# A change to a kernel

A Trainium2 kernel in Tile for eight cores. Each change is traced through the code before it is run; then its result is given, and at the end why.

## The inputs

From the reference program:

~~~python
D_MODEL = 1024
BATCH = 1
SEQ = 1024
DEPTH = 1
GRID_W = 64
N_MEM = 256
HEAD_DIM = 64
NA_HEADS = 6
NA_WIDTH = NA_HEADS * HEAD_DIM
NA_WIN_ROWS = 8
NA_WIN_COLS = 16
RW_HEADS = 6
RW_WIDTH = RW_HEADS * HEAD_DIM
DECAY_LORA = 64
AAA_LORA = 64
GATE_LORA = 128
MEM_HEADS = 4
MEM_WIDTH = MEM_HEADS * HEAD_DIM
N_BRANCH = 3
N_EXPERTS = 16
EC_CAPACITY = 2
EXPERT_FF = 2 * D_MODEL
RMS_EPS = 1e-6
GN_EPS = 64e-5
IN_WIDTHS = (NA_WIDTH, NA_WIDTH, NA_WIDTH, RW_WIDTH, RW_WIDTH, RW_WIDTH, DECAY_LORA, AAA_LORA, GATE_LORA, MEM_WIDTH, D_MODEL, D_MODEL, D_MODEL)
D_IN = sum(IN_WIDTHS)
kernel_name = 'hybrid_na_rwkv7_mem_ecmoe_encoder'
~~~

The reference program's inputs, by name, type and shape, before any split over the cores:

~~~text
x: bfloat16 [1, 1024, 1024]
mem: bfloat16 [1, 256, 1024]
norm_mix_g: bfloat16 [1, 1024]
norm_mem_g: bfloat16 [1, 1024]
w_in: bfloat16 [1, 1024, 5888]
na_rpb: bfloat16 [1, 6, 15, 31]
rw_mu_rkv: bfloat16 [1, 2, 3, 384]
rw_mu_w: bfloat16 [1, 2, 64]
rw_mu_a: bfloat16 [1, 2, 64]
rw_w0: bfloat16 [1, 2, 384]
rw_w2: bfloat16 [1, 2, 64, 384]
rw_a0: bfloat16 [1, 2, 384]
rw_a2: bfloat16 [1, 2, 64, 384]
rw_k_k: bfloat16 [1, 384]
rw_k_a: bfloat16 [1, 384]
rw_r_k: bfloat16 [1, 6, 64]
rw_g2: bfloat16 [1, 128, 384]
rw_ln_g: bfloat16 [1, 384]
rw_ln_b: bfloat16 [1, 384]
w_mem_kv: bfloat16 [1, 1024, 512]
w_branch_na: bfloat16 [1, 384, 1024]
w_branch_rw: bfloat16 [1, 384, 1024]
w_branch_mem: bfloat16 [1, 256, 1024]
w_out: bfloat16 [1, 1024, 1024]
norm_ffn_g: bfloat16 [1, 1024]
w_router: bfloat16 [1, 1024, 16]
w_exp_gate: bfloat16 [1, 16, 1024, 2048]
w_exp_up: bfloat16 [1, 16, 1024, 2048]
w_exp_down: bfloat16 [1, 16, 2048, 1024]
norm_final_g: bfloat16 [1024]
~~~

## The kernel

This version passes the check below. Parts that the changes do not touch are left out, as marked.

~~~python
import contextlib
import math
import concourse.bass as bass
from concourse import mybir
from concourse.kernels.custom_comms.mesh import (
    tile_mesh_allgather_device,
    tile_mesh_alltoall_device,
    tile_mesh_reducescatter_device,
)
BF = mybir.dt.bfloat16
F16 = mybir.dt.float16
F32 = mybir.dt.float32
AF = mybir.ActivationFunctionType
OP = mybir.AluOpType
AX = mybir.AxisListType
DUMP = None
GROUPS = [list(range(8))]
NEG = -1e30
EC = math.exp(-0.5)
def input_shard_spec():
    e = (None, ("core_a", "core_b", "hbm"), None, None)
    return {"w_exp_gate": e, "w_exp_up": e, "w_exp_down": e}
def kernel(tc, ins, outs):
    nc = tc.nc
    V, S, G, T = nc.vector, nc.scalar, nc.gpsimd, nc.tensor
    out = outs[0]
    I = {k: (v[0] if len(v.shape) > 1 else v[:]) for k, v in ins.items()}
    pid = nc.partition_id()
    hd = pid % 6
    ds = bass.ds
    def mm(o, l, r, start=True, stop=True, **kw):
        return T.matmul(o, lhsT=l, rhs=r, start=start, stop=stop, **kw)
    rr = [0.0, 0.0]
    def evac(o, i):
        a = rr[0] + 0.48 <= rr[1] + 0.6
        rr[1 - a] += 0.48 if a else 0.6
        if a:
            S.activation(o, i, AF.Copy)
        else:
            V.tensor_copy(o, i)
    def dump(n, ap):
        if DUMP is not None:
            DUMP(n, ap)
    with contextlib.ExitStack() as top:
        cp = top.enter_context(tc.tile_pool(name="const", bufs=1))
        pp = top.enter_context(tc.tile_pool(name="persist", bufs=1))
        front = contextlib.ExitStack()
        rwst = contextlib.ExitStack()
        mp = front.enter_context(tc.tile_pool(name="merge", bufs=1))
        bp = front.enter_context(tc.tile_pool(name="regB", bufs=1))
        gp = front.enter_context(tc.tile_pool(name="gatew", bufs=2))
        tl = front.enter_context(tc.tile_pool(name="tmpl", bufs=2))
        fp = rwst.enter_context(tc.tile_pool(name="rw", bufs=1, side="right"))
        ap = rwst.enter_context(tc.tile_pool(name="regA", bufs=1, side="right"))
        tp = rwst.enter_context(tc.tile_pool(name="tmp", bufs=2, side="right"))
        ps = top.enter_context(tc.tile_pool(name="psum", bufs=2, space=bass.MemoryType.PSUM))
        def psum(tag, shape, dt=F32, bufs=None):
            return ps.tile(shape, dt, name=tag, tag=tag, bufs=bufs)
        ld = nc.sync
        X = pp.tile([128, 8, 1024], BF, name="X", tag="X")
# ... lines 61 to 63 left out
        gcols = cp.tile([128, 3, 8], BF, name="gcols")
        ld.dma_start(out=gcols[:, 0, :], in_=I["norm_mix_g"].rearrange("(i p) -> p i", p=128))
        WQ = fp.tile([128, 8, 640], BF, name="WQ", tag="C")
        wv = I["w_in"].rearrange("(i p) c -> p i c", p=128)
# ... lines 68 to 71 left out
        mu = cp.tile([128, 6], BF, name="mu")
# ... lines 73 to 75 left out
        for part, c, src in (
            (0, 4, I["rw_mu_w"]), (64, 4, I["rw_mu_a"]),
            (0, 0, mur[:, 0, hs]), (64, 0, mur[:, 1, hs]), (64, 2, mur[:, 2, hs]),
        ):
            ld.dma_start(out=mu[part : part + 64, c : c + 2], in_=src.rearrange("d x -> x d"))
        wa = cp.tile([128, 2, 128], BF, name="wa")
        G.memset(wa[:], 0.0)
        wab = cp.tile([1, 2, 128], BF, name="wab")
# ... lines 84 to 87 left out
        rows = cp.tile([128, 5, 64], BF, name="rows")
        for j, src in enumerate((I["rw_k_k"][hs], I["rw_k_a"][hs], I["rw_r_k"].rearrange("h d -> (h d)")[hs], I["rw_ln_g"][hs], I["rw_ln_b"][hs])):
            ld.dma_start(out=rows[:, j, :], in_=src.partition_broadcast(128))
        g2 = cp.tile([128, 64], BF, name="g2")
        ld.dma_start(out=g2[:], in_=I["rw_g2"][:, hs])
        for j, n in ((1, "norm_mem_g"), (2, "norm_ffn_g")):
            ld.dma_start(out=gcols[:, j, :], in_=I[n].rearrange("(i p) -> p i", p=128))
        Rt = fp.tile([15, 128], BF, name="Rt")
        G.memset(Rt[:], 0.0)
        ld.dma_start(out=Rt[:, 48:79], in_=I["na_rpb"][ds(hd, 1), :, :].rearrange("h a b -> (h a) b"))
        Rd = nc.dram_tensor("rpb_skew", [15, 8192], BF)
        ld.dma_start(
            out=Rd[:, :].rearrange("a (w j) -> a w j", j=128), in_=Rt[:].unsqueeze(1).broadcast_to([15, 64, 128])
        )
        BT = fp.tile([128, 15, 64], BF, name="BT")
        skew = Rd[:, 63 : 63 + 8128].rearrange("a (w x) -> w a x", x=127)
        ld.dma_start(out=BT[0:64, :, :], in_=skew[:, :, 0:64])
        ld.dma_start(out=BT[64:128, 1:15, :], in_=skew[:, 0:14, 0:64])
        BI = fp.tile([128, 8, 64], BF, name="BI")
        ld.dma_start(out=BI[0:64, :, :], in_=skew[:, 3:11, 0:64])
        ld.dma_start(out=BI[64:128, :, :], in_=skew[:, 3:11, 0:64])
        G.memset(BT[64:128, 0:1, :], 0.0)
        ME = mp.tile([128, 2, 1024], BF, name="ME", tag="ME")
        WM = gp.tile([128, 8, 512], BF, name="WM", tag="gw")
        WMQ = gp.tile([128, 8, 256], BF, name="WMQ", tag="gw")
        ld.dma_start(out=ME[:], in_=I["mem"].rearrange("(i p) d -> p i d", p=128))
        ld.dma_start(out=WM[:], in_=I["w_mem_kv"].rearrange("(i p) c -> p i c", p=128))
        ld.dma_start(out=WMQ[:], in_=wv[:, :, 2560:2816])
        gfin = cp.tile([128, 1024], BF, name="gfin")
        wr = cp.tile([128, 8, 16], BF, name="wr")
        def tri(name, dt, base, cm, step):
            t = cp.tile([128, 128], dt, name=name)
            G.memset(t[:], 1.0)
            G.affine_select(out=t[:], in_=t[:], compare_op=OP.is_ge, fill=0.0, base=base, pattern=[[step, 128]], channel_multiplier=cm)
            return t
# ... lines 123 to 126 left out
        ident = cp.tile([128, 128], F32, name="ident")
        V.tensor_tensor(out=ident[:], in0=U0[:], in1=L0[:], op=OP.mult)
        idh = cp.tile([128, 128], F16, name="idh")
        V.tensor_copy(idh[:], ident[:])
        idb = cp.tile([128, 128], BF, name="idb")
        V.tensor_copy(idb[:], ident[:])
        mlo = cp.tile([128, 2], F32, name="mlo")
# ... lines 134 to 136 left out
        mlos = cp.tile([128, 2], F32, name="mlos")
        V.tensor_scalar(out=mlos[:], in0=mlo[:], scalar1=-EC, scalar2=None, op0=OP.mult)
        Lm = cp.tile([128, 4, 128], F32, name="Lm")
        for j, (m, c) in enumerate(((U0, 0), (L0, 1), (U1, 0), (L1, 1))):
            V.tensor_scalar(out=Lm[:, j, :], in0=m[:], scalar1=mlo[:, c : c + 1], scalar2=-EC, op0=OP.subtract, op1=OP.mult)
        masks = cp.tile([128, 2, 512], BF, name="masks")
# ... lines 143 to 145 left out
        mab = cp.tile([128, 2, 128], BF, name="mab")
        V.tensor_scalar(out=mab[:, 0, :], in0=L1[:], scalar1=-1.0, scalar2=None, op0=OP.mult)
        V.tensor_scalar(out=mab[:, 1, :], in0=U1[:], scalar1=-1.0, scalar2=None, op0=OP.mult)
        u1b = cp.tile([128, 128], BF, name="u1b")
        V.tensor_copy(u1b[:], U1[:])
        idn = cp.tile([128, 128], BF, name="idn")
        V.tensor_scalar(out=idn[:], in0=ident[:], scalar1=-1.0, scalar2=None, op0=OP.mult)
        onesb = cp.tile([128, 128], BF, name="onesb")
        G.memset(onesb[:], 1.0)
        onesf = cp.tile([128, 128], F32, name="onesf")
        G.memset(onesf[:], 1.0)
        mhalf = cp.tile([128, 16], F32, name="mhalf")
        G.memset(mhalf[:], -0.5)
        iot = cp.tile([128, 128], F16, name="iot")
        G.iota(iot[:], pattern=[[1, 128]], base=0, channel_multiplier=0, allow_small_or_imprecise_dtypes=True)
        kc = cp.tile([128, 8], F32, name="kc")
        G.iota(kc[:], pattern=[[-128, 8]], base=896, channel_multiplier=0, allow_small_or_imprecise_dtypes=True)
        muf = cp.tile([128, 2, 6], F32, name="muf")
        V.tensor_copy(muf[:, 0, :], mu[:])
        V.tensor_scalar(out=muf[:, 1, :], in0=mu[:], scalar1=-1.0, scalar2=1.0, op0=OP.mult, op1=OP.add)
        gcf = cp.tile([128, 3, 8], F32, name="gcf")
        V.tensor_copy(gcf[:, 0, :], gcols[:, 0, :])
        V.tensor_copy(gcf[:, 1:3, :], gcols[:, 1:3, :])
        omka = cp.tile([128, 64], F16, name="omka")
        V.tensor_scalar(out=omka[:], in0=rows[:, 1, :], scalar1=-1.0, scalar2=1.0, op0=OP.mult, op1=OP.add)
        NM = cp.tile([128, 64], BF, name="NM")
        G.memset(NM[:], 0.0)
        for h0 in (0, 64):
# ... lines 174 to 176 left out
            G.affine_select(out=a, in_=a, compare_op=OP.is_ge, fill=NEG, base=-9, pattern=[[-1, 48]], channel_multiplier=1)
        def na_bias():
            for t, n in ((BT, 15), (BI, 8)):
                V.tensor_tensor(out=t[:], in0=t[:], in1=NM[:].unsqueeze(1).broadcast_to([128, n, 64]), op=OP.add)
        def rstd_of(ss, n):
            r = tl.tile([128, n], F32, name="rstd")
            V.tensor_scalar(out=r[:], in0=ss, scalar1=1.0 / 1024, scalar2=1e-6, op0=OP.mult, op1=OP.add)
            G.tensor_tensor(out=r[:], in0=r[:], in1=mhalf[:, 0:1], op=OP.pow)
            return r
        def norm_tile(src, dst):
            ss = tl.tile([128, 1], F32, name="ss")
            jk = tl.tile([128, 1024], BF, name="junk")
            S.activation(jk[:], src, AF.Square, accum_out=ss[:])
            r = rstd_of(ss[:], 1)
            V.tensor_scalar(out=dst, in0=src, scalar1=r[:], scalar2=None, op0=OP.mult)
        hT = bp.tile([128, 8, 1024], F16, name="hT", offset=0)
        HX = ap.tile([128, 8, 1024], F16, name="HX", offset=0)
        ss8 = fp.tile([128, 8], F32, name="ss8")
        rs8 = fp.tile([128, 8], F32, name="rs8")
        for q in range(2):
            qs = slice(q * 4, q * 4 + 4)
            for i in range(q * 4, q * 4 + 4):
                jk = tl.tile([128, 1024], BF, name="junk")
# ... lines 200 to 216 left out
        xO = pp.tile([128, 1024], BF, name="xO")
        G.tensor_copy(xO[:], X[:, ds(pid, 1), :].rearrange("p a b -> p (a b)"))
        hO = mp.tile([128, 8, 128], F16, name="hO")
        G.tensor_copy(hO[:], hT[:, :, ds(pid * 128, 128)])
        na_bias()
        def proj(c0):
            halves = []
            for h in range(2):
                p = psum("mm", [128, 512], bufs=4)
                for dt in range(8):
                    mm(p[:], WQ[:, dt, c0 : c0 + 128], hT[:, dt, h * 512 : h * 512 + 512], dt == 0, dt == 7)
                halves.append(p)
            return halves
        def mixed(c0, rows_, mc, name):
            lo, hi = rows_
            hv = proj(c0)
            o = [fp.tile([128, 1024], F16, name=f"{name}{d}", tag=f"{name}{d}") for d in range(2)]
            p16 = tp.tile([128, 1024], F16, name="p16", tag="pw", bufs=5)
            for h in range(2):
                hs_ = slice(h * 512, h * 512 + 512)
                S.activation(p16[lo:hi, hs_], hv[h][lo:hi, :], AF.Copy)
                S.activation(o[0][lo:hi, hs_], hv[h][lo:hi, :], AF.Copy, scale=muf[lo:hi, 1, mc : mc + 1])
            V.tensor_scalar(out=o[1][lo:hi, :], in0=p16[lo:hi, :], scalar1=muf[lo:hi, 1, mc + 1 : mc + 2], scalar2=None, op0=OP.mult)
            for d in range(2):
                sh = tp.tile([128, 1026], F16, name="shf", tag="pw", bufs=5)
                G.memset(sh[:, 0:1], 0.0)
                G.memset(sh[:, 1025:1026], 0.0)
                V.tensor_scalar(out=sh[lo:hi, 1:1025], in0=p16[lo:hi, :], scalar1=muf[lo:hi, 0, mc + d : mc + d + 1], scalar2=None, op0=OP.mult)
                V.tensor_tensor(out=o[d][lo:hi, :], in0=o[d][lo:hi, :], in1=sh[lo:hi, 2 * d : 2 * d + 1024], op=OP.add)
            return hv, o
        _, LWA = mixed(384, (0, 128), 4, "lwa")
        for d in range(2):
            S.activation(LWA[d][0:64, :], LWA[d][0:64, :], AF.Tanh)
        _, RK = mixed(0, (0, 128), 0, "rk")
        hv1, VM = mixed(128, (64, 128), 2, "vm")
        QN = fp.tile([64, 1024], F16, name="QN")
        for h in range(2):
            S.activation(QN[:, h * 512 : h * 512 + 512], hv1[h][0:64, :], AF.Copy, scale=0.125)
        ZT = fp.tile([128, 8, 2, 64], F32, name="ZT", tag="D")
        AH = fp.tile([128, 8, 2, 64], F16, name="AH")
# ... lines 257 to 267 left out
        V.tensor_scalar(out=ZT[:], in0=ZT[:], scalar1=0.5, scalar2=0.5, op0=OP.mult, op1=OP.add)
        V.tensor_scalar(out=AH[:], in0=AH[:], scalar1=0.5, scalar2=0.5, op0=OP.mult, op1=OP.add)
        TM = fp.tile([128, 8, 384], F16, name="TM")
# ... lines 271 to 285 left out
        Vv = TM[:, :, 256:384].rearrange("p c (d x) -> p c d x", d=2)
        def bc(ap):
            return ap.unsqueeze(1).unsqueeze(1).broadcast_to([128, 8, 2, 64])
        def t4(name, dt, tag=None, off=None):
            if off is not None:
                return ap.tile([128, 8, 2, 64], dt, name=name, offset=off)
            return fp.tile([128, 8, 2, 64], dt, name=name, tag=tag or name)
        def cd(t):
            return t[:].rearrange("p c d x -> p (c d) x")
        KK = t4("KK", F16, off=0)
        SQ = t4("SQ", F32, off=12288)
        NS = fp.tile([128, 16], F32, name="NS")
        EX = t4("EX", BF, off=4096)
        EN = t4("EN", BF, off=6144)
        EP = t4("EP", BF, off=8192)
        KA = t4("KA", F16, off=2048)
        at, rt, bt, kt = (t4(n, BF, tag=g) for n, g in (("at", "rk0"), ("rt", "rk1"), ("bt", "vm0"), ("kt", "vm1")))
        KP = t4("KP", F16)
        V.tensor_tensor(out=KK[:], in0=Kv, in1=bc(rows[:, 0, :]), op=OP.mult)
        S.activation(SQ[:], KK[:], AF.Square)
        V.tensor_reduce(out=NS[:], in_=cd(SQ), axis=AX.X, op=OP.add)
        G.tensor_tensor(out=NS[:], in0=NS[:], in1=mhalf[:], op=OP.pow)
        V.tensor_scalar(out=NS[:], in0=NS[:], scalar1=1e12, scalar2=None, op0=OP.min)
        def cum(j):
            p = psum("mm", [128, 8, 64], bufs=4)
            mm(p[:], Lm[:, j, :], ZT[:, :, j % 2, :])
            return p
# ... lines 313 to 318 left out
        V.tensor_tensor(out=KP[:], in0=AH[:], in1=bc(rows[:, 1, :]), op=OP.mult)
        V.tensor_tensor(out=KP[:], in0=KP[:], in1=bc(omka[:]), op=OP.add)
        V.tensor_tensor(out=KP[:], in0=KP[:], in1=Kv, op=OP.mult)
        V.tensor_tensor(out=rt[:], in0=EP[:], in1=Rv, op=OP.mult)
        V.tensor_tensor(out=kt[:], in0=KP[:], in1=EN[:], op=OP.mult)
        V.tensor_tensor(out=cd(KK), in0=cd(KK), in1=NS[:].unsqueeze(2).broadcast_to([128, 16, 64]), op=OP.mult)
        V.tensor_tensor(out=at[:], in0=KK[:], in1=EX[:], op=OP.mult)
        V.tensor_tensor(out=KA[:], in0=KK[:], in1=AH[:], op=OP.mult)
        V.tensor_tensor(out=bt[:], in0=KA[:], in1=EN[:], op=OP.mult)
# ... lines 328 to 333 left out
        EE = fp.tile([128, 8, 2], F32, name="EE")
        S.activation(EE[:], pe[:], AF.Exp)
        ec = fp.tile([128, 8], F32, name="ec")
        V.tensor_tensor(out=ec[:, 0:7], in0=EE[:, 0:7, 1], in1=EE[:, 1:8, 0], op=OP.mult)
        hv3 = proj(512)
        SGL = fp.tile([128, 1024], F16, name="SGL", tag="lwa0")
        for h in range(2):
            S.activation(SGL[:, h * 512 : h * 512 + 512], hv3[h][:], AF.Tanh, scale=0.5)
        G.tensor_scalar(out=SGL[:], in0=SGL[:], scalar1=0.5, scalar2=0.5, op0=OP.mult, op1=OP.add)
        hv2 = proj(256)
        KV = fp.tile([128, 1024], F16, name="KV")
        for h in range(2):
            evac(KV[:, h * 512 : h * 512 + 512], hv2[h][:])
        SEND = mp.tile([128, 8, 128], F16, name="SEND")
        YT = mp.tile([128, 8, 128], F16, name="YT")
        TH = mp.tile([128, 3, 1024], F16, name="TH")
        WB = bp.tile([128, 8, 1024], BF, name="WB", offset=0)
        for n, k0, kn in (("w_branch_na", 0, 3), ("w_branch_rw", 3, 3), ("w_branch_mem", 6, 2)):
            nc.sync.dma_start(out=WB[:, k0 : k0 + kn, :], in_=I[n].rearrange("(i p) c -> p i c", p=128))
        wrg = cp.tile([128, 8, 16], F16, name="wrg")
        selw = cp.tile([16, 2, 128], F32, name="selw")
        G.tensor_copy(selw[:], ident[0:16, ds(pid * 2, 2)].unsqueeze(2).broadcast_to([16, 2, 128]))
        MG = mp.tile([128, 1024], F16, name="MG")
        def work():
            MH = mp.tile([128, 2, 1024], F16, name="MH", tag="MH")
            for i in range(2):
                norm_tile(ME[:, i, :], MH[:, i, :])
            mT = mp.tile([128, 8, 256], F16, name="mT", tag="mT")
            for dt in range(8):
                pt = psum("fl", [128, 2, 128], F16)
                for i in range(2):
                    T.transpose(pt[:, i, :], MH[:, i, dt * 128 : dt * 128 + 128], idh[:])
                S.activation(mT[:, dt, :], pt[:].rearrange("p a b -> p (a b)"), AF.Copy, scale=gcf[:, 1, dt : dt + 1])
                if dt % 2:
                    yield
            mk = mp.tile([128, 2, 256], F16, name="mk")
            mv = mp.tile([128, 2, 256], F16, name="mv")
            mq = mp.tile([128, 2, 128], F16, name="mq")
# ... lines 372 to 389 left out
            MP = mp.tile([128, 4, 256], F16, name="MP")
            for j in range(2):
                mx = tl.tile([128, 2, 3], F32, name="memx")
# ... lines 393 to 404 left out
                PT = tl.tile([128, 4, 128], F16, name="naPT")
                evac(PT[:], pt[:])
                yield
                py = psum("fl", [128, 128])
                for u in range(2):
                    hh = j * 2 + u
                    for m in range(2):
                        mm(py[u * 64 : u * 64 + 64, :], mv[:, m, hh * 64 : hh * 64 + 64], PT[:, u * 2 + m, :], m == 0, m == 1)
                S.activation(YT[:, 6 + j, :], py[:], AF.Copy)
                yield
            for b in range(6):
                gw = gp.tile([128, 8, 512], BF, name="gw", tag="gw")
                nc.sync.dma_start(out=gw[:], in_=wv[:, :, 2816 + b * 512 : 2816 + b * 512 + 512])
                p = psum("fl", [128, 512])
                for dt in range(8):
                    mm(p[:], hO[:, dt, :], gw[:, dt, :], dt == 0, dt == 7)
                yield
                S.activation(TH[:, b // 2, (b % 2) * 512 : (b % 2) * 512 + 512], p[:], AF.Tanh, scale=0.5)
            for hf in range(2):
                cs = slice(hf * 512, hf * 512 + 512)
                p = psum("fl", [128, 512])
                for k in range(2):
                    mm(p[:], YT[:, 6 + k, :], WB[:, 6 + k, cs], k == 0, k == 1)
                V.scalar_tensor_tensor(out=MG[:, cs], in0=TH[:, 2, cs], scalar=1.0, in1=p[:], op0=OP.add, op1=OP.mult)
                yield
            VN = fp.tile([128, 15, 64], F16, name="VN")
            pt = psum("fl", [128, 16, 64], F16)
            for j in range(15):
                T.transpose(pt[:, j, :], KV[64:128, j * 64 : j * 64 + 128], idh[64:128, 64:128])
            V.tensor_copy(VN[:], pt[:, 0:15, :])
            for i in range(8):
                r0 = 2 * i
                rs = [min(max(r0 + b - 4, 0), 8) for b in range(2)]
                d0 = rs[0] - r0 + 7
                bias = BI[:].rearrange("p a b -> p (a b)") if rs[0] != rs[1] else BT[:, d0 : d0 + 8, :].rearrange("p a b -> p (a b)")
                p = psum("fl", [128, 512])
                mm(p[:], idb[:], bias, True, False, skip_group_check=True)
                for b in range(2):
                    mm(p[b * 64 : b * 64 + 64, :], QN[:, (r0 + b) * 64 : (r0 + b) * 64 + 64], KV[0:64, rs[b] * 64 : rs[b] * 64 + 512], False, True, skip_group_check=True)
                mx = tl.tile([128, 3], F32, name="namx")
                V.tensor_reduce(out=mx[:, 0:1], in_=p[:], axis=AX.X, op=OP.max, negate=True)
                pr = tl.tile([128, 512], F16, name="napr")
                S.activation(pr[:], p[:], AF.Exp, bias=mx[:, 0:1], accum_out=mx[:, 1:2])
                V.reciprocal(mx[:, 2:3], mx[:, 1:2])
                yield
                pt = psum("fl", [128, 4, 128], F16)
                for j in range(4):
                    T.transpose(pt[:, j, :], pr[:, j * 128 : j * 128 + 128], idh[:])
                PT = tl.tile([128, 4, 128], F16, name="naPT")
                evac(PT[:], pt[:])
                yield
                py = psum("fl", [128, 64])
                for b in range(2):
                    for j in range(4):
                        mm(py[b * 64 : b * 64 + 64, :], PT[:, j, b * 64 : b * 64 + 64], VN[:, rs[b] + 2 * j, :], j == 0, j == 3)
                S.activation(SEND[:, i, 0:64], py[:], AF.Copy, scale=mx[:, 2:3])
                yield
        work = work()
        def fill(n=1):
            for _ in range(n):
                next(work, None)
        CT = fp.tile([128, 8, 4, 128], BF, name="CT", tag="C")
        for cpair in range(4):
            pt = psum("xa", [128, 2, 4, 128], BF)
            for u in range(2):
                for j, src in enumerate((at, rt, bt, kt)):
                    T.transpose(pt[:, u, j, :], src[:, cpair * 2 + u, :, :].rearrange("p d x -> p (d x)"), idb[:])
            evac(CT[:, cpair * 2 : cpair * 2 + 2], pt[:])
        SC = ap.tile([128, 16, 512], BF, name="SC", offset=0)
        SA = fp.tile([128, 16, 128], BF, name="SA")
# ... lines 475 to 497 left out
        XB = fp.tile([128, 16, 128], BF, name="XB", tag="D")
        for gg in range(2):
# ... lines 500 to 510 left out
            for l in range(7):
                for st_ in grp:
                    g, xp, cur = st_
                    nxt = []
                    if l < 6:
                        pw = tp.tile([128, 4, 2, 128], BF, name="pw", tag="pw", bufs=5)
# ... lines 517 to 529 left out
                    xb = tp.tile([128, 4, 128], BF, name="xb", bufs=4)
# ... lines 531 to 537 left out
        MT = fp.tile([128, 8, 128], BF, name="MT", tag="MT")
        G.memset(MT[:], 0.0)
        NN = fp.tile([128, 8, 64], F32, name="NN")
        QT = fp.tile([128, 8, 128], BF, name="QT")
# ... lines 542 to 555 left out
        V.tensor_tensor(out=NN[:, 0:7, :], in0=pN[:, 0:7, :], in1=ec[:, 0:7].unsqueeze(2).broadcast_to([128, 7, 64]), op=OP.mult)
        SB = fp.tile([128, 8, 64], BF, name="SB")
        SY = fp.tile([128, 8, 64], BF, name="SY")
# ... lines 559 to 561 left out
        for s_ in range(1, 7):
# ... lines 563 to 565 left out
            base = tp.tile([128, 64], F32, name="base")
            V.scalar_tensor_tensor(out=base[:], in0=prev, scalar=e, in1=NN[:, s_, :], op0=OP.mult, op1=OP.add)
            V.scalar_tensor_tensor(out=SB[:, s_ + 1, :], in0=sn[:], scalar=e, in1=base[:], op0=OP.mult, op1=OP.add)
            sf = tp.tile([128, 64], F32, name="sf")
            V.scalar_tensor_tensor(out=sf[:], in0=sn[:], scalar=e, in1=base[:], op0=OP.mult, op1=OP.add)
            prev = sf[:]
        for s_ in range(8):
            G.tensor_copy(SY[0:64, s_, :], SB[0:64, s_, :])
            G.tensor_copy(SY[64:128, 7 - s_, :], SB[64:128, s_, :])
        for hf in range(2):
            pq = psum("mm", [128, 4, 128], bufs=4)
            for u in range(4):
                c = hf * 4 + u
                for d in range(2):
                    n = c * 2 + d
                    mm(pq[d * 64 : d * 64 + 64, u, :], XB[:, n, 0:64], SC[:, n, 128:256])
            V.tensor_tensor(out=QT[:, hf * 4 : hf * 4 + 4, :], in0=pq[:], in1=CT[:, hf * 4 : hf * 4 + 4, 1, :], op=OP.add)
        BN = t4("BN", F16, tag="AH")
        BS = fp.tile([128, 16], F32, name="BS")
        BO = fp.tile([128, 8, 64], F32, name="BO")
        G.tensor_tensor(out=BN[:], in0=KP[:], in1=Rv, op=OP.mult)
        G.tensor_tensor(out=BN[:], in0=BN[:], in1=bc(rows[:, 2, :]), op=OP.mult)
        V.tensor_reduce(out=BS[:], in_=cd(BN), axis=AX.X, op=OP.add)
# ... lines 589 to 591 left out
        G.tensor_tensor(out=BO[:], in0=BN[:, :, 0, :], in1=BN[:, :, 1, :], op=OP.add)
        def b8(a):
            return a.unsqueeze(2).broadcast_to([128, 8, 64])
        def bw(a):
            return a.unsqueeze(1).broadcast_to([128, 8, 64])
        GT = fp.tile([128, 8, 64], F32, name="GT", tag="lwa1")
# ... lines 598 to 601 left out
        G.tensor_tensor(out=BO[:], in0=BO[:], in1=bw(rows[:, 4, :]), op=OP.add)
        G.tensor_tensor(out=BO[:], in0=BO[:], in1=GT[:], op=OP.mult)
        G.tensor_tensor(out=GT[:], in0=GT[:], in1=bw(rows[:, 3, :]), op=OP.mult)
# ... lines 605 to 612 left out
        YS = fp.tile([128, 8, 64], F32, name="YS", tag="rk0")
        YQ = fp.tile([128, 8, 64], F32, name="YQ", tag="rk1")
        st = fp.tile([128, 4, 8], F32, name="gnst")
        V.tensor_reduce(out=st[:, 0, :], in_=pY[:], axis=AX.X, op=OP.add)
        V.tensor_scalar(out=st[:, 1, :], in0=st[:, 0, :], scalar1=1.0 / 64, scalar2=None, op0=OP.mult)
        V.tensor_tensor(out=YS[:], in0=pY[:], in1=b8(st[:, 1, :]), op=OP.subtract)
        S.activation(YQ[:], YS[:], AF.Square)
        V.tensor_reduce(out=st[:, 2, :], in_=YQ[:], axis=AX.X, op=OP.add)
        V.tensor_scalar(out=st[:, 2, :], in0=st[:, 2, :], scalar1=1.0 / 64, scalar2=64e-5, op0=OP.mult, op1=OP.add)
        G.tensor_tensor(out=st[:, 2, :], in0=st[:, 2, :], in1=mhalf[:, 0:8], op=OP.pow)
        V.tensor_tensor(out=YS[:], in0=YS[:], in1=GT[:], op=OP.mult)
        V.tensor_tensor(out=YS[:], in0=YS[:], in1=b8(st[:, 2, :]), op=OP.mult)
        V.tensor_tensor(out=SEND[:, :, 64:128], in0=YS[:], in1=BO[:], op=OP.add)
        for _ in work:
            pass
        dump("SEND", SEND[:]); dump("TH", TH[:]); dump("YTm", YT[:, 6:8, :])
        tp = tl
        WO = pp.tile([128, 8, 1024], BF, name="WO", tag="X")
        nc.sync.dma_start(out=gfin[:], in_=I["norm_final_g"].partition_broadcast(128))
        nc.sync.dma_start(out=wr[:], in_=I["w_router"].rearrange("(i p) e -> p i e", p=128))
        V.tensor_tensor(out=wrg[:], in0=wr[:], in1=gcf[:, 2, :].unsqueeze(2).broadcast_to([128, 8, 16]), op=OP.mult)
        nc.sync.dma_start(out=WO[:], in_=I["w_out"].rearrange("(i p) c -> p i c", p=128))
        rwst.close()
        wp = top.enter_context(tc.tile_pool(name="wexp", bufs=10, side="right", reuse_waits="tile"))
        wchunks = {}
        def load_expert(e):
            for fb in range(4):
                for n in ("w_exp_gate", "w_exp_up"):
                    t = wp.tile([128, 8, 512], BF, name="wch")
                    nc.sync.dma_start(out=t[:], in_=I[n][e].rearrange("(i p) f -> p i f", p=128)[:, :, fb * 512 : fb * 512 + 512])
                    wchunks[(e, n, fb)] = t
            for fb in range(4):
                t = wp.tile([128, 4, 1024], BF, name="wch")
                nc.sync.dma_start(out=t[:], in_=I["w_exp_down"][e].rearrange("(i p) f -> p i f", p=128)[:, fb * 4 : fb * 4 + 4, :])
                wchunks[(e, "d", fb)] = t
        load_expert(0)
        RECV = mp.tile([128, 2, 8, 64], F16, name="RECV")
        tile_mesh_alltoall_device(
            tc, RECV[:], SEND[:].rearrange("p s (b f) -> p s b f", b=2), "R p S b f -> S p b R f", replica_groups=GROUPS
        )
        for br in range(2):
            pt = psum("fl", [128, 3, 128], F16)
            for k in range(3):
                T.transpose(pt[:, k, :], RECV[:, br, 2 * k : 2 * k + 2, :].rearrange("p a b -> p (a b)"), idh[:])
            evac(YT[:, br * 3 : br * 3 + 3, :], pt[:])
        MH2 = mp.tile([128, 1024], F16, name="MH2")
        MG2 = mp.tile([128, 2, 1024], F16, name="MG2", tag="MH")
        mgT = mp.tile([128, 8, 128], F16, name="mgT", tag="t2a")
        for hf in range(2):
            cs = slice(hf * 512, hf * 512 + 512)
            for b, k0 in ((0, 0), (1, 3)):
                p = psum("mm", [128, 512], bufs=4)
                for k in range(3):
                    mm(p[:], YT[:, k0 + k, :], WB[:, k0 + k, cs], k == 0, k == 2)
                V.scalar_tensor_tensor(out=MG2[:, b, cs], in0=TH[:, b, cs], scalar=1.0, in1=p[:], op0=OP.add, op1=OP.mult)
                V.tensor_tensor(out=(MG, MH2)[b][:, cs], in0=MG[:, cs], in1=MG2[:, b, cs], op=OP.add)
            pt = psum("fl", [128, 4, 128], F16)
            for k in range(4):
                T.transpose(pt[:, k, :], MH2[:, (hf * 4 + k) * 128 : (hf * 4 + k) * 128 + 128], idh[:])
            S.activation(mgT[:, hf * 4 : hf * 4 + 4, :], pt[:], AF.Copy, scale=0.5)
        dump("MH2", MH2[:])
        x1 = pp.tile([128, 1024], F32, name="x1")
        HN = pp.tile([128, 1024], F16, name="HN")
        AFF = pp.tile([128, 16], F32, name="AFF")
        AFT = pp.tile([16, 128], F32, name="AFT")
        px = [psum("mm", [128, 512], bufs=4) for _ in range(2)]
        for q in range(2):
            for hf in range(2):
                for k in range(q * 4, q * 4 + 4):
                    mm(px[hf][:], mgT[:, k, :], WO[:, k, hf * 512 : hf * 512 + 512], k == 0, k == 7)
        ssx = tp.tile([128, 2], F32, name="ssx")
        for hf in range(2):
            cs = slice(hf * 512, hf * 512 + 512)
            V.tensor_tensor(out=x1[:, cs], in0=px[hf][:], in1=xO[:, cs], op=OP.add)
            jk = tp.tile([128, 512], BF, name="junk")
            S.activation(jk[:], x1[:, cs], AF.Square, accum_out=ssx[:, hf : hf + 1])
        V.tensor_tensor(out=ssx[:, 0:1], in0=ssx[:, 0:1], in1=ssx[:, 1:2], op=OP.add)
        rx = rstd_of(ssx[:, 0:1], 1)
        dump("x1", x1[:])
        hfT = mp.tile([128, 8, 128], F16, name="hfT", tag="t2a")
        pl = psum("fl", [128, 16])
        for hf in range(2):
            cs = slice(hf * 512, hf * 512 + 512)
            if hf:
# ... lines 697 to 700 left out
            for k in range(4):
                T.transpose(pt[:, k, :], HN[:, (hf * 4 + k) * 128 : (hf * 4 + k) * 128 + 128], idh[:])
            if hf:
                S.activation(hfT[:, hf * 4 : hf * 4 + 4, :], pt[:], AF.Copy)
            else:
                V.tensor_copy(hfT[:, hf * 4 : hf * 4 + 4, :], pt[:])
        for k in range(8):
            mm(pl[:], hfT[:, k, :], wrg[:, k, :], k == 0, k == 7)
        sm = tp.tile([128, 4], F32, name="smx")
        V.tensor_reduce(out=sm[:, 0:1], in_=pl[:], axis=AX.X, op=OP.max, negate=True)
        aex = tp.tile([128, 16], F32, name="aex")
        S.activation(aex[:], pl[:], AF.Exp, bias=sm[:, 0:1], accum_out=sm[:, 1:2])
        V.reciprocal(sm[:, 2:3], sm[:, 1:2])
        V.tensor_scalar(out=AFF[:], in0=aex[:], scalar1=sm[:, 2:3], scalar2=None, op0=OP.mult)
        pa = psum("fl", [16, 128])
        T.transpose(pa[:], AFF[:], ident[:])
        V.tensor_copy(AFT[:], pa[:])
        dump("HN", HN[:]); dump("aff", AFF[:])
        front.close()
        ep = top.enter_context(tc.tile_pool(name="exp", bufs=1, reuse_waits="tile"))
        tp = top.enter_context(tc.tile_pool(name="etmp", bufs=2, reuse_waits="tile"))
        HA = ep.tile([128, 8, 1024], F16, name="HA", tag="HA")
        AA = ep.tile([128, 8, 16], F32, name="AA")
        AT = ep.tile([16, 8, 128], F32, name="AT")
        with tc.collective(replica_groups=GROUPS, shared_outs=[HA[:], AA[:], AT[:]], sems=3) as cc:
            s1, s2, s3 = cc.sems
            i3 = cc.remote_dma_broadcast_einops(AT[:], AFT[:], remote_sem=s3, repeat="R p f -> S p R f")
            i2 = cc.remote_dma_broadcast_einops(AA[:], AFF[:], remote_sem=s2, repeat="R p f -> S p R f")
            i1 = cc.remote_dma_broadcast_einops(HA[:], HN[:], remote_sem=s1, repeat="R p f -> S p R f")
            cc.wait_inc(s3, i3, acquire=[AT[:]])
            cc.wait_inc(s2, i2, acquire=[AA[:]])
            cc.wait_inc(s1, i1, acquire=[HA[:]])
        load_expert(1)
        aff = ep.tile([128, 2, 8], F32, name="aff")
        V.tensor_copy(aff[:], AA[:, :, ds(pid * 2, 2)].rearrange("p i e -> p e i"))
        cnt = psum("xa", [128, 2, 8])
        slot = ep.tile([128, 8, 2], F32, name="slot")
        PM = ep.tile([128, 2, 8, 128], F16, name="PM")
        hl = ep.tile([128, 2, 8, 2], F16, name="hl")
        V.tensor_copy(hl[:, :, :, 0], aff[:])
        V.tensor_tensor(out=hl[:, :, :, 1], in0=aff[:], in1=hl[:, :, :, 0], op=OP.subtract)
        vs = ep.tile([128, 2], F32, name="vs")
        xe = ep.tile([128, 2, 8, 128], F16, name="xe")
        rowts = []
        for e in range(2):
            rowt = tp.tile([128, 8, 128], F32, name="rowt")
# ... lines 747 to 751 left out
        for e in range(2):
            rowt = rowts[e]
            rc = tp.tile([128, 8], F32, name="rc")
            V.memset(rc[:, 7:8], 0.0)
            dgc = tp.tile([128, 8, 128], BF, name="dgc", bufs=1)
            V.tensor_tensor(out=dgc[:], in0=rowt[:], in1=aff[:, e, :].unsqueeze(2).broadcast_to([128, 8, 128]), op=OP.is_lt)
            for b in range(8):
                mm(cnt[:, e, b : b + 1], dgc[:, b, :], onesb[:, 0:1], e == 0 and b == 0, False, skip_group_check=True)
            for i in range(7):
                cm = tp.tile([128, 7, 128], BF, name="cmp", bufs=3)
                V.tensor_scalar(
                    out=cm[:, 0 : 7 - i, :].rearrange("p a b -> p (a b)"),
                    in0=rowt[:, i + 1 : 8, :].rearrange("p a b -> p (a b)"),
                    scalar1=aff[:, e, i : i + 1], scalar2=0.0, op0=OP.is_le, op1=OP.add, accum_out=rc[:, i : i + 1],
                )
                for b in range(i + 1, 8):
                    mm(cnt[:, e, b : b + 1], cm[:, b - i - 1, :], onesb[:, 0:1], False, i == b - 1, skip_group_check=True)
            V.tensor_tensor(out=rc[:], in0=kc[:], in1=rc[:], op=OP.subtract)
            V.tensor_tensor(out=rc[:], in0=cnt[:, e, :], in1=rc[:], op=OP.add)
            sel = tp.tile([128, 8], BF, name="sel")
            V.tensor_scalar(out=sel[:], in0=rc[:], scalar1=128.0, scalar2=None, op0=OP.is_lt)
            psl = psum("fl", [128, 8])
            mm(psl[:], u1b[:], sel[:], True, False, skip_group_check=True)
            for s_ in range(1, 8):
# ... lines 776 to 796 left out
        SO = ep.tile([128, 8, 2], F32, name="SO")
        tile_mesh_alltoall_device(tc, SO[:], slot[:], replica_groups=GROUPS)
        PO = ep.tile([128, 16, 128], F16, name="PO", tag="PO")
        for k in range(16):
            V.tensor_scalar(out=PO[:, k, :], in0=iot[:], scalar1=SO[:, k // 2, k % 2 : k % 2 + 1], scalar2=None, op0=OP.is_equal)
        PTO = ep.tile([128, 16, 128], F16, name="PTO")
# ... lines 803 to 807 left out
        YE = ep.tile([128, 2, 1024], BF, name="YE")
        acc = [psum("xa", [128, 512], bufs=2) for _ in range(2)]
        YA = []
        for e in range(2):
            aT = tp.tile([128, 16, 128], BF, name="aT")
            for fb in range(4):
# ... lines 814 to 818 left out
                th = tp.tile([128, 512], F32, name="th")
                S.activation(th[:], pg[:], AF.Tanh, scale=0.5)
                V.scalar_tensor_tensor(out=th[:], in0=th[:], scalar=1.0, in1=pg[:], op0=OP.add, op1=OP.mult)
                ac = tp.tile([128, 512], BF, name="ac")
# ... lines 823 to 827 left out
            ya = ep.tile([128, 8192], BF, name=f"YA{e}", tag=("YA", "HA")[e])
# ... lines 829 to 838 left out
        ss2 = tp.tile([128, 4], F32, name="ss2")
# ... lines 840 to 842 left out
        for n, (c0, w, yv) in enumerate(YA[1]):
# ... lines 844 to 848 left out
            jk = tp.tile([128, 512], BF, name="cjunk")
            S.activation(jk[:, 0:w], x1[:, cs], AF.Square, accum_out=ss2[:, n : n + 1])
        FO = ep.tile([128, 1024], BF, name="FO", tag="PO")
        r = tp.tile([128, 1], F32, name="rstd")
        V.tensor_reduce(out=r[:], in_=ss2[:, 0:3], axis=AX.X, op=OP.add)
        V.tensor_scalar(out=r[:], in0=r[:], scalar1=1.0 / 1024, scalar2=1e-6, op0=OP.mult, op1=OP.add)
        G.tensor_tensor(out=r[:], in0=r[:], in1=mhalf[:, 0:1], op=OP.pow)
        FA = ep.tile([128, 4, 8, 256], BF, name="FA", tag="YA")
# ... lines 857 to 863 left out
~~~

## The check

Each version is built for the chip and then run in the instruction-level simulator with its race detector on. The run must end, and the outputs must be finite and agree with the reference within bounds. A version can fail by a data race, a semaphore race, a deadlock, NaN or inf, wrong values, a read of memory that it has not written, or a refusal by the build. The simulator fills memory that was never written with NaN and refuses most reads of bytes that still belong to an earlier tile. Tile gives a tile its slot at its first write; tiles of one tag take their slots in the order in which the code first writes them, while other ready work may be reordered; a deadlock over slots is found when the kernel is built.

## Change 1, to the kernel above

~~~diff
--- before.py
+++ after.py
@@ -99,11 +99,11 @@
         ld.dma_start(
             out=Rd[:, :].rearrange("a (w j) -> a w j", j=128), in_=Rt[:].unsqueeze(1).broadcast_to([15, 64, 128])
         )
-        BT = fp.tile([128, 15, 64], BF, name="BT")
+        BT = mp.tile([128, 15, 64], BF, name="BT")
         skew = Rd[:, 63 : 63 + 8128].rearrange("a (w x) -> w a x", x=127)
         ld.dma_start(out=BT[0:64, :, :], in_=skew[:, :, 0:64])
         ld.dma_start(out=BT[64:128, 1:15, :], in_=skew[:, 0:14, 0:64])
-        BI = fp.tile([128, 8, 64], BF, name="BI")
+        BI = mp.tile([128, 8, 64], BF, name="BI")
         ld.dma_start(out=BI[0:64, :, :], in_=skew[:, 3:11, 0:64])
         ld.dma_start(out=BI[64:128, :, :], in_=skew[:, 3:11, 0:64])
         G.memset(BT[64:128, 0:1, :], 0.0)
@@ -249,7 +249,7 @@
             S.activation(LWA[d][0:64, :], LWA[d][0:64, :], AF.Tanh)
         _, RK = mixed(0, (0, 128), 0, "rk")
         hv1, VM = mixed(128, (64, 128), 2, "vm")
-        QN = fp.tile([64, 1024], F16, name="QN")
+        QN = mp.tile([64, 1024], F16, name="QN")
         for h in range(2):
             S.activation(QN[:, h * 512 : h * 512 + 512], hv1[h][0:64, :], AF.Copy, scale=0.125)
         ZT = fp.tile([128, 8, 2, 64], F32, name="ZT", tag="D")
@@ -341,7 +341,7 @@
             S.activation(SGL[:, h * 512 : h * 512 + 512], hv3[h][:], AF.Tanh, scale=0.5)
         G.tensor_scalar(out=SGL[:], in0=SGL[:], scalar1=0.5, scalar2=0.5, op0=OP.mult, op1=OP.add)
         hv2 = proj(256)
-        KV = fp.tile([128, 1024], F16, name="KV")
+        KV = mp.tile([128, 1024], F16, name="KV")
         for h in range(2):
             evac(KV[:, h * 512 : h * 512 + 512], hv2[h][:])
         SEND = mp.tile([128, 8, 128], F16, name="SEND")
@@ -351,9 +351,36 @@
         for n, k0, kn in (("w_branch_na", 0, 3), ("w_branch_rw", 3, 3), ("w_branch_mem", 6, 2)):
             nc.sync.dma_start(out=WB[:, k0 : k0 + kn, :], in_=I[n].rearrange("(i p) c -> p i c", p=128))
         wrg = cp.tile([128, 8, 16], F16, name="wrg")
-        selw = cp.tile([16, 2, 128], F32, name="selw")
-        G.tensor_copy(selw[:], ident[0:16, ds(pid * 2, 2)].unsqueeze(2).broadcast_to([16, 2, 128]))
+        selw = cp.tile([48, 2, 128], BF, name="selw")
+        selc = cp.tile([48, 2], F32, name="selc")
+        G.tensor_copy(selc[:], ident[0:48, ds(pid * 2, 2)])
+        for m in (16, 32):
+            G.tensor_tensor(out=selc[:], in0=selc[:], in1=ident[0:48, ds(pid * 2 + m, 2)], op=OP.add)
+        G.tensor_copy(selw[:], selc[:].unsqueeze(2).broadcast_to([48, 2, 128]))
         MG = mp.tile([128, 1024], F16, name="MG")
+        wchunks = {}
+        def load_chunks(e, lo, hi, gate=None):
+            for k in range(lo, hi):
+                if k < 2:
+                    if k == 0:
+                        xw = pp.tile([128, 2, 8, 512], BF, name="XW", tag="X")
+                        wchunks[(e, "x")] = xw
+                    t = wchunks[(e, "x")][:, k]
+                else:
+                    t = wp.tile([128, 8, 512], BF, name="wch")[:]
+                if k >= 8:
+                    t = t.rearrange("p a b -> p (a b)").rearrange("p (a b) -> p a b", a=4)
+                    src = I["w_exp_down"][e].rearrange("(i p) f -> p i f", p=128)[:, (k - 8) * 4 : (k - 8) * 4 + 4, :]
+                    key = (e, "d", k - 8)
+                else:
+                    n = ("w_exp_gate", "w_exp_up")[k % 2]
+                    src = I[n][e].rearrange("(i p) f -> p i f", p=128)[:, :, (k // 2) * 512 : (k // 2) * 512 + 512]
+                    key = (e, n, k // 2)
+                if gate is not None:
+                    S.activation(t[0:1, 0, 0:1], gate, AF.Copy)
+                nc.sync.dma_start(out=t, in_=src)
+                wchunks[key] = t
+        load_chunks(0, 0, 2)
         def work():
             MH = mp.tile([128, 2, 1024], F16, name="MH", tag="MH")
             for i in range(2):
@@ -412,27 +439,14 @@
                         mm(py[u * 64 : u * 64 + 64, :], mv[:, m, hh * 64 : hh * 64 + 64], PT[:, u * 2 + m, :], m == 0, m == 1)
                 S.activation(YT[:, 6 + j, :], py[:], AF.Copy)
                 yield
-            for b in range(6):
-                gw = gp.tile([128, 8, 512], BF, name="gw", tag="gw")
-                nc.sync.dma_start(out=gw[:], in_=wv[:, :, 2816 + b * 512 : 2816 + b * 512 + 512])
-                p = psum("fl", [128, 512])
-                for dt in range(8):
-                    mm(p[:], hO[:, dt, :], gw[:, dt, :], dt == 0, dt == 7)
-                yield
-                S.activation(TH[:, b // 2, (b % 2) * 512 : (b % 2) * 512 + 512], p[:], AF.Tanh, scale=0.5)
-            for hf in range(2):
-                cs = slice(hf * 512, hf * 512 + 512)
-                p = psum("fl", [128, 512])
-                for k in range(2):
-                    mm(p[:], YT[:, 6 + k, :], WB[:, 6 + k, cs], k == 0, k == 1)
-                V.scalar_tensor_tensor(out=MG[:, cs], in0=TH[:, 2, cs], scalar=1.0, in1=p[:], op0=OP.add, op1=OP.mult)
-                yield
-            VN = fp.tile([128, 15, 64], F16, name="VN")
+            VN = mp.tile([128, 15, 64], F16, name="VN")
             pt = psum("fl", [128, 16, 64], F16)
             for j in range(15):
                 T.transpose(pt[:, j, :], KV[64:128, j * 64 : j * 64 + 128], idh[64:128, 64:128])
             V.tensor_copy(VN[:], pt[:, 0:15, :])
-            for i in range(8):
+            yield
+            st = {}
+            def na_scores(i):
                 r0 = 2 * i
                 rs = [min(max(r0 + b - 4, 0), 8) for b in range(2)]
                 d0 = rs[0] - r0 + 7
@@ -446,18 +460,42 @@
                 pr = tl.tile([128, 512], F16, name="napr")
                 S.activation(pr[:], p[:], AF.Exp, bias=mx[:, 0:1], accum_out=mx[:, 1:2])
                 V.reciprocal(mx[:, 2:3], mx[:, 1:2])
-                yield
+                st[i] = (rs, mx, pr)
+            na_scores(0)
+            yield
+            for i in range(8):
+                rs, mx, pr = st[i]
                 pt = psum("fl", [128, 4, 128], F16)
                 for j in range(4):
                     T.transpose(pt[:, j, :], pr[:, j * 128 : j * 128 + 128], idh[:])
                 PT = tl.tile([128, 4, 128], F16, name="naPT")
                 evac(PT[:], pt[:])
                 yield
+                if i < 7:
+                    na_scores(i + 1)
+                    yield
                 py = psum("fl", [128, 64])
                 for b in range(2):
                     for j in range(4):
                         mm(py[b * 64 : b * 64 + 64, :], PT[:, j, b * 64 : b * 64 + 64], VN[:, rs[b] + 2 * j, :], j == 0, j == 3)
                 S.activation(SEND[:, i, 0:64], py[:], AF.Copy, scale=mx[:, 2:3])
+                yield
+            for b in range(6):
+                gw = gp.tile([128, 8, 512], BF, name="gw", tag="gw")
+                nc.sync.dma_start(out=gw[:], in_=wv[:, :, 2816 + b * 512 : 2816 + b * 512 + 512])
+                p = psum("fl", [128, 512])
+                for dt in range(8):
+                    mm(p[:], hO[:, dt, :], gw[:, dt, :], dt == 0, dt == 7)
+                    if dt == 3:
+                        yield
+                S.activation(TH[:, b // 2, (b % 2) * 512 : (b % 2) * 512 + 512], p[:], AF.Tanh, scale=0.5)
+                yield
+            for hf in range(2):
+                cs = slice(hf * 512, hf * 512 + 512)
+                p = psum("fl", [128, 512])
+                for k in range(2):
+                    mm(p[:], YT[:, 6 + k, :], WB[:, 6 + k, cs], k == 0, k == 1)
+                V.scalar_tensor_tensor(out=MG[:, cs], in0=TH[:, 2, cs], scalar=1.0, in1=p[:], op0=OP.add, op1=OP.mult)
                 yield
         work = work()
         def fill(n=1):
@@ -569,6 +607,7 @@
             sf = tp.tile([128, 64], F32, name="sf")
             V.scalar_tensor_tensor(out=sf[:], in0=sn[:], scalar=e, in1=base[:], op0=OP.mult, op1=OP.add)
             prev = sf[:]
+            fill()
         for s_ in range(8):
             G.tensor_copy(SY[0:64, s_, :], SB[0:64, s_, :])
             G.tensor_copy(SY[64:128, 7 - s_, :], SB[64:128, s_, :])
@@ -623,33 +662,25 @@
         V.tensor_tensor(out=YS[:], in0=YS[:], in1=GT[:], op=OP.mult)
         V.tensor_tensor(out=YS[:], in0=YS[:], in1=b8(st[:, 2, :]), op=OP.mult)
         V.tensor_tensor(out=SEND[:, :, 64:128], in0=YS[:], in1=BO[:], op=OP.add)
-        for _ in work:
-            pass
-        dump("SEND", SEND[:]); dump("TH", TH[:]); dump("YTm", YT[:, 6:8, :])
         tp = tl
-        WO = pp.tile([128, 8, 1024], BF, name="WO", tag="X")
         nc.sync.dma_start(out=gfin[:], in_=I["norm_final_g"].partition_broadcast(128))
         nc.sync.dma_start(out=wr[:], in_=I["w_router"].rearrange("(i p) e -> p i e", p=128))
         V.tensor_tensor(out=wrg[:], in0=wr[:], in1=gcf[:, 2, :].unsqueeze(2).broadcast_to([128, 8, 16]), op=OP.mult)
-        nc.sync.dma_start(out=WO[:], in_=I["w_out"].rearrange("(i p) c -> p i c", p=128))
+        WO = []
+        for h in range(2):
+            t = gp.tile([128, 4, 1024], BF, name="WO", tag="gw")
+            nc.sync.dma_start(out=t[:], in_=I["w_out"].rearrange("(i p) c -> p i c", p=128)[:, h * 4 : h * 4 + 4, :])
+            WO.append(t)
+        fill(100)
+        dump("SEND", SEND[:]); dump("TH", TH[:]); dump("YTm", YT[:, 6:8, :])
         rwst.close()
         wp = top.enter_context(tc.tile_pool(name="wexp", bufs=10, side="right", reuse_waits="tile"))
-        wchunks = {}
-        def load_expert(e):
-            for fb in range(4):
-                for n in ("w_exp_gate", "w_exp_up"):
-                    t = wp.tile([128, 8, 512], BF, name="wch")
-                    nc.sync.dma_start(out=t[:], in_=I[n][e].rearrange("(i p) f -> p i f", p=128)[:, :, fb * 512 : fb * 512 + 512])
-                    wchunks[(e, n, fb)] = t
-            for fb in range(4):
-                t = wp.tile([128, 4, 1024], BF, name="wch")
-                nc.sync.dma_start(out=t[:], in_=I["w_exp_down"][e].rearrange("(i p) f -> p i f", p=128)[:, fb * 4 : fb * 4 + 4, :])
-                wchunks[(e, "d", fb)] = t
-        load_expert(0)
+        load_chunks(0, 2, 5)
         RECV = mp.tile([128, 2, 8, 64], F16, name="RECV")
         tile_mesh_alltoall_device(
             tc, RECV[:], SEND[:].rearrange("p s (b f) -> p s b f", b=2), "R p S b f -> S p b R f", replica_groups=GROUPS
         )
+        load_chunks(0, 5, 9, RECV[0:1, 0, 0, 0:1])
         for br in range(2):
             pt = psum("fl", [128, 3, 128], F16)
             for k in range(3):
@@ -674,12 +705,14 @@
         x1 = pp.tile([128, 1024], F32, name="x1")
         HN = pp.tile([128, 1024], F16, name="HN")
         AFF = pp.tile([128, 16], F32, name="AFF")
-        AFT = pp.tile([16, 128], F32, name="AFT")
+        AFT = pp.tile([48, 128], BF, name="AFT")
+        A3 = pp.tile([128, 3, 16], BF, name="A3")
+        A3r = pp.tile([128, 16], F32, name="A3r")
         px = [psum("mm", [128, 512], bufs=4) for _ in range(2)]
         for q in range(2):
             for hf in range(2):
                 for k in range(q * 4, q * 4 + 4):
-                    mm(px[hf][:], mgT[:, k, :], WO[:, k, hf * 512 : hf * 512 + 512], k == 0, k == 7)
+                    mm(px[hf][:], mgT[:, k, :], WO[q][:, k % 4, hf * 512 : hf * 512 + 512], k == 0, k == 7)
         ssx = tp.tile([128, 2], F32, name="ssx")
         for hf in range(2):
             cs = slice(hf * 512, hf * 512 + 512)
@@ -712,8 +745,12 @@
         S.activation(aex[:], pl[:], AF.Exp, bias=sm[:, 0:1], accum_out=sm[:, 1:2])
         V.reciprocal(sm[:, 2:3], sm[:, 1:2])
         V.tensor_scalar(out=AFF[:], in0=aex[:], scalar1=sm[:, 2:3], scalar2=None, op0=OP.mult)
-        pa = psum("fl", [16, 128])
-        T.transpose(pa[:], AFF[:], ident[:])
+        V.tensor_copy(A3[:, 0, :], AFF[:])
+        V.tensor_tensor(out=A3r[:], in0=AFF[:], in1=A3[:, 0, :], op=OP.subtract)
+        V.tensor_copy(A3[:, 1, :], A3r[:])
+        V.tensor_tensor(out=A3[:, 2, :], in0=A3r[:], in1=A3[:, 1, :], op=OP.subtract)
+        pa = psum("fl", [48, 128], BF)
+        T.transpose(pa[:], A3[:].rearrange("p a b -> p (a b)"), idb[:])
         V.tensor_copy(AFT[:], pa[:])
         dump("HN", HN[:]); dump("aff", AFF[:])
         front.close()
@@ -721,7 +758,7 @@
         tp = top.enter_context(tc.tile_pool(name="etmp", bufs=2, reuse_waits="tile"))
         HA = ep.tile([128, 8, 1024], F16, name="HA", tag="HA")
         AA = ep.tile([128, 8, 16], F32, name="AA")
-        AT = ep.tile([16, 8, 128], F32, name="AT")
+        AT = ep.tile([48, 8, 128], BF, name="AT")
         with tc.collective(replica_groups=GROUPS, shared_outs=[HA[:], AA[:], AT[:]], sems=3) as cc:
             s1, s2, s3 = cc.sems
             i3 = cc.remote_dma_broadcast_einops(AT[:], AFT[:], remote_sem=s3, repeat="R p f -> S p R f")
@@ -730,7 +767,8 @@
             cc.wait_inc(s3, i3, acquire=[AT[:]])
             cc.wait_inc(s2, i2, acquire=[AA[:]])
             cc.wait_inc(s1, i1, acquire=[HA[:]])
-        load_expert(1)
+        load_chunks(0, 9, 12, AT[0:1, 0, 0:1])
+        load_chunks(1, 0, 12)
         aff = ep.tile([128, 2, 8], F32, name="aff")
         V.tensor_copy(aff[:], AA[:, :, ds(pid * 2, 2)].rearrange("p i e -> p e i"))
         cnt = psum("xa", [128, 2, 8])
@@ -762,8 +800,10 @@
                 V.tensor_scalar(
                     out=cm[:, 0 : 7 - i, :].rearrange("p a b -> p (a b)"),
                     in0=rowt[:, i + 1 : 8, :].rearrange("p a b -> p (a b)"),
-                    scalar1=aff[:, e, i : i + 1], scalar2=0.0, op0=OP.is_le, op1=OP.add, accum_out=rc[:, i : i + 1],
+                    scalar1=aff[:, e, i : i + 1], scalar2=None, op0=OP.is_le,
                 )
+                cj = tp.tile([128, 896], BF, name="cj")
+                S.activation(cj[:, 0 : 896 - i * 128], cm[:, 0 : 7 - i, :].rearrange("p a b -> p (a b)"), AF.Copy, accum_out=rc[:, i : i + 1])
                 for b in range(i + 1, 8):
                     mm(cnt[:, e, b : b + 1], cm[:, b - i - 1, :], onesb[:, 0:1], False, i == b - 1, skip_group_check=True)
             V.tensor_tensor(out=rc[:], in0=kc[:], in1=rc[:], op=OP.subtract)
~~~

### Trace

1. The diff, in order.
- BT, BI, QN and KV move from `fp` (right) to `mp` (left).
- `selw` becomes [48,2,128] bf16, and a new `selc` [48,2] feeds it.
- `load_chunks` replaces `load_expert`. `XW` takes tag "X", and chunks 2 to 11 use `wp` with an optional ACT gate write.
- In `work`, neighbourhood attention moves ahead of the gate projections, `na_scores` is pipelined, and VN moves to `mp`.
- One `fill()` joins the state scan.
- WO becomes two `gp` tiles of tag "gw", first written before `fill(100)`.
- AFT and AT become [48,...] bf16, with new `A3` and `A3r`.
- Counting gains an ACT pass into a new `cj` tile.

2. selw. `ident[0:48, ds(pid * 2 + m, 2)]` with pid 7 and m 32 reads columns 46 and 47, inside 128. For pid 3, selc column 0 has ones at rows 6, 22 and 38. The columns of A3 are (a b) with b=16, so expert 6 sits at 6, 22 and 38. The layouts agree.

3. Precision of the split. A3 holds a rounded bf16, the rounded residual and the last residual: 8+8+8 bits cover fp32's 24. `A3[:, 2, :]` is written exactly. The fp32 sum in PSUM gives back the value, so `is_lt` and `is_le` against `aff` keep their ties. The consuming lines 747 to 751 are left out.

4. Transpose. `pa` is [48,128] bf16, the input [128,48] bf16 and the identity `idb` bf16. The Trainium skill's PSUM page says transposes write the input dtype uncast, and that 2-byte pairs land properly at unit step and even length, starting on a 4-byte boundary: 128 columns from the start of `pa` qualify.

5. load_chunks. The call `load_chunks(0, 0, 2)` touches only XW, so the later definition of `wp` does no harm. X's last printed read is the `xO` copy, which precedes it. For k=8 the AP is reshaped to [128,4,1024] and the source takes rows 0 to 3; for k=11, rows 12 to 15. Keys give fb 0 to 3 for all three matrices. Expert 0 uses k=2..11, exactly ten `wp` slots, so no gate write waits for a slot. Expert 1's XW waits for expert 0's reads of fb 0, whose operands are loaded earlier on the queue.

6. Gates. `S.activation(t[0:1, 0, 0:1], gate, AF.Copy)` is a [1,1] write followed by a DMA over it; Tile orders that write pair. RECV and AT are written by the collectives before the gate reads them.

7. Attention pipeline. `na_scores(0)` fills napr slot 0 and namx slot 0 before trip i=0. The transposes read them, `na_scores(1)` takes slot 1, and the output copy reads `mx` of 0. At trip 1, `na_scores(2)` needs slot 0, whose last read came at the end of trip 0. At trip 7 no new score is made. Two slots suffice. The local `st = {}` does not collide with the outer `st` tile. SEND's columns 0 to 63 are all written before the exchange.

8. WO against gw. Tag "gw" has two slots. Both WO halves are first written before `fill(100)`. Would a gate tile `gw` still to come wait for WO, whose release needs the `px` matmuls, which need TH? That cycle exists only if some gate block is unissued when WO is written. The six added `fill()` calls are visible, but the other fill calls and some yields lie in left-out lines. Open, and not guessed.

9. WO values. For q=1, k=4 to 7 reads `WO[1][:, 0..3]`, which is rows 4 to 7 of w_out. Correct.

10. Counting. `cm` is now plain 0/1, and ACT sums 896 − 128i columns into `rc[:, i : i + 1]` in fp32. Trip 0 covers 896, trip 6 covers 128, and column 7 is memset. The accumulated counts are exact small integers.

11. Space before `front.close()`, bytes per partition, printed tiles. const 14784, persist 25056, merge 37376+8960=46336, regB 16384, gatew 16384, tmpl about 8704, wexp 81920. The sum is about 209568. The limit in the Trainium skill's SBUF page, about 208 KiB usable, is 212992. This phase fits by about 3 KiB.

12. Space in the expert phase.
- const 14784 plus persist 25056 = 39840; wexp 81920.
- `exp`: HA 16384, AA 512, AT 2048, PM 4096, xe 4096, PO 4096, PTO 4096, YE 4096, YA 16384, small tiles 288: 56096.
- `etmp`: rowt 8192, dgc 2048, cmp 5376, cj 3584, aT 8192, th 4096, ac 2048, cjunk 2048, small tiles 256: 35840.

The total is 213696, which is 704 over 212992.

13. Check against the passing code. There AT was 4096 (+2048), selw 1024 against 544 (+480), AFT 512 against AFT+A3+A3r of 416 (+96), and no cj (−3584). That gives 212736, which fits with 256 spare. So the change grows this phase by 960 bytes where the printed tiles leave 256. The margin is thin: small-tile padding and the exact reserve could shift it, and left-out tiles can only add.

14. Weighing. The data paths, slot rotations, dtypes and gates all close. Two exposures remain: the WO/gw slot cycle, undecided by printed lines, and the expert-phase space, where `cj` with two slots of 1792 bytes pushes the printed sum past the stated limit. Space is refused at build and rests on printed shapes, so it ranks first. The forecast is a build refusal for space, with real doubt because the limit is stated as approximate.

Verdict before the run: the build refuses it (chance of passing: 45 in 100).

### Result

The version was refused by the build.

~~~text
ValueError: Not enough space for pool "etmp" with 35 kb per partition, max_allocated=0 in MemoryType.SB. There was 34.15625 kb per partition left
Pool allocated at kernel.py:758
~~~

## Trying a fix

Steps 12 and 13 found it: step 12's 35840 bytes for "etmp" are the message's 35 kb, against 34.15625 kb (34976 bytes) left, 864 short. The new `cj` takes two slots of 1792. A repair must free 864 bytes; one slot serves, because nothing reads `cj`.

~~~diff
--- before.py
+++ after.py
@@ -803,5 +803,5 @@
                     scalar1=aff[:, e, i : i + 1], scalar2=None, op0=OP.is_le,
                 )
-                cj = tp.tile([128, 896], BF, name="cj")
+                cj = tp.tile([128, 896], BF, name="cj", bufs=1)
                 S.activation(cj[:, 0 : 896 - i * 128], cm[:, 0 : 7 - i, :].rearrange("p a b -> p (a b)"), AF.Copy, accum_out=rc[:, i : i + 1])
                 for b in range(i + 1, 8):
~~~

With one slot for `cj`, "etmp" falls to 34048 bytes, or 33.25 kb, and leaves 928 spare. The single slot cannot deadlock: each `cj` is only written by its activation, and the sum goes to `rc`. The refusal came at the pool, before slots were scheduled, so step 8's cycle between `WO` and `gw` may still be hidden. It depends on fill calls in left-out lines and is the main risk. Chance of passing: 77 in 100.

The patched version deadlocked.

~~~text
concourse.bass_interp.DeadlockException: Deadlock detected!
Tile XW_2247 (needed by I-2248, InstDMACopy from kernel.py::381) is waiting for a slot of tag 'X' of pool 'persist' (bufs=1); all of that tag's slots are held by XW_725.
Tile gw_2008 (needed by I-2009, InstDMACopy from kernel.py::485) is waiting for a slot of tag 'gw' (without tag= or offset=, a tile's tag is its name) of pool 'gatew' (bufs=2); all of that tag's slots are held by WO_2004, WO_2006.
If the tiles on a line above must be live at the same time, raise bufs= for their tag or give some of them another tag.
Core 0, ins I-2011, InstMatmult from kernel.py::32 deadlocked waiting for instruction I-2009, InstDMACopy from kernel.py::485 to complete in instruction I-2011
Core 0, ins I-2012, InstMatmult from kernel.py::32 deadlocked waiting for instruction I-2009, InstDMACopy from kernel.py::485 to complete in instruction I-2012
[cut]
~~~

### A second try, on top of the first

The run shows that the space fault is gone and that it hid another one. `gw_2008`, wanted by I-2009 (line 485), waits for tag "gw", whose two slots `WO_2004` and `WO_2006` hold. Some gate block therefore was not yet issued when both `WO` halves were written, so `fill(100)` first writes its `gw` behind them. `WO` is released only by the `px` matmuls, which need `mgT`; that comes from `MG2`, whose inputs include `TH`, and `TH` needs every gate block. This closes the cycle that step 8 left open. The line on `XW_2247` likely follows from it: expert 0's reads of `XW_725` come after the stalled phase. The message is cut. The repair must write every `gw` before `WO`. Draining `work` first does that; a third slot of 8192 bytes would exceed step 11's 3 KiB.

~~~diff
--- before.py
+++ after.py
@@ -667,4 +667,5 @@
         nc.sync.dma_start(out=wr[:], in_=I["w_router"].rearrange("(i p) e -> p i e", p=128))
         V.tensor_tensor(out=wrg[:], in0=wr[:], in1=gcf[:, 2, :].unsqueeze(2).broadcast_to([128, 8, 16]), op=OP.mult)
+        fill(100)
         WO = []
         for h in range(2):
@@ -672,5 +673,4 @@
             nc.sync.dma_start(out=t[:], in_=I["w_out"].rearrange("(i p) c -> p i c", p=128)[:, h * 4 : h * 4 + 4, :])
             WO.append(t)
-        fill(100)
         dump("SEND", SEND[:]); dump("TH", TH[:]); dump("YTm", YT[:, 6:8, :])
         rwst.close()
~~~

After the move all six `gw` tiles precede `WO`, and each is released by its own eight matmuls, which need only `hO` and the weights, so no wait leads back to `WO`. No space changes. Expert 1's `XW` then waits only for expert 0's matmuls. What could remain is a further fault behind the cut message, or a race or wrong value in the new gates or `AT` layout that only a completed run would show. Chance of passing: 80 in 100.

The patched version passed the check.

The second run confirms both edits together: `etmp` fits and no slot cycle remains; the patched version was not run on a chip. The patch cures both faults. It gives up issuing the `WO` loads ahead of the unfinished gate blocks, and one `cj` slot. "which need only `hO` and the weights" omits the slot for `p = psum("fl", [128, 512])`. That expert 0's matmuls release `XW` rests on left-out lines. "The repair must write every `gw` before `WO`" is too strict: with only the first half of `WO` ahead of the gate blocks, one slot of "gw" would stay free for them. That version was not run.

## Why change 1 failed

The first rule comes from the message: a pool needs its whole size per partition when it is placed. The earlier kernel needed 32256 bytes for this pool of the 32352 then left; having no `cj`, with 96 bytes to spare, is what protected it.

The second rule is that Tile gives a tile its slot at its first write, and tiles of one tag are first written in code order. Tiles written ahead of others of their tag on which their own release depends must therefore leave at least one slot for those others. The two halves of `WO` took both slots of "gw" and left none.

Before the change, `WO` had tag "X" of the pool `persist`, so it never competed with the gate tiles. It was also written only after `for _ in work:` had drained the generator. The change took away both protections: `XW` took tag "X", and `WO` moved to "gw", ahead of the drain.

On a chip. The build refuses this version, so no program exists and nothing reaches a chip.

The trace in hindsight. The forecast of a refusal for space was right. Step 12 decided it with its `etmp` sum, and step 13's growth of 960 bytes also stands.

Step 12's other pools, 177856 bytes, fall 160 short of the 178016 that the message implies under a 212992-byte limit. So the real excess is 864 rather than the printed tiles' 704, and the earlier spare is 96 rather than 256. The exact reserve may account for this, as step 13 allowed. The message does not print the limit.

Step 8's slot question is now answered. Once the pool fitted, the build found the very cycle that the step described and left open, so at least one gate block was still unissued when `WO` was written. The patched version drains `work` first and passes. Step 11's phase fitted too, since the patched version keeps the same tiles there.

To carry over. When a change adds a scratch tile to a pool opened with `bufs=2`, multiply its bytes by the inherited count and add up every pool live at that point, net of what the same change frees. When it moves a tile to a shared tag, check that every tile of that tag on which its own release depends is first written before it, or that a slot stays free for those written after it, generators included.
